# Two transformer blocks with modulation, top-k attention, gated convolution and feed-forwards

A Trainium2 kernel in raw Bass, and a series of changes to it. Each change is traced through the code, then its result is given.

Weights pass through numbered batches: the sync engine (SP) loads batch b into `RAW[b % 2]`, the scalar engine (ACT) copies a float32r high part into `WH` (`w_hi`), the vector engine (DVE) subtracts to get `WL` (`w_lo`), and the tensor engine (PE) forms each product from three matmuls and counts the stage in `pe_done`. During the 34 stages of ffn1, the 4 of wo_b and the 34 of ffn2, `mods` computes one of 72 modulation blocks per stage. For block m = j + m0, SP loads `MW[t]`, DVE accumulates into `MACC` in eight steps counted by `mod_s`, PE sums over partitions into `B[4 + t]` (`mod_done`), and ACT copies the sums to `MOD` (`mod_out`). The SBUF tensors of `ff`, `ld`, `a1` and `a2` reuse the same bytes, so `HH`, `MW`, `XIN`, `QA` and `TA` share one range. Only explicit semaphore waits order the engines and the loads.

## The inputs

The reference program's inputs, by name, type and shape:

~~~text
x: float32 [1, 512, 1024]
g_ffn1: float32 [1, 1024]
w1_gate: float32 [1, 1024, 2816]
w1_up: float32 [1, 1024, 2816]
w1_down: float32 [1, 2816, 1024]
g_mix: float32 [1, 1024]
w_in: float32 [1, 1024, 2416]
g_q_lat: float32 [1, 384]
g_kv_lat: float32 [1, 256]
w_uq: float32 [1, 384, 768]
w_ukv: float32 [1, 256, 1024]
w_out: float32 [1, 1024, 1024]
g_ffn2: float32 [1, 1024]
w2_gate: float32 [1, 1024, 2816]
w2_up: float32 [1, 1024, 2816]
w2_down: float32 [1, 2816, 1024]
g_final: float32 [1024]
c_2: float32 [1, 1024]
ctx_2: float32 [1, 256, 1024]
c_ctx_2: float32 [1024]
w_mod_2: float32 [1, 1024, 9216]
b_mod_2: float32 [1, 9216]
norm1_g_2: float32 [1, 1024]
norm2_g_2: float32 [1, 1024]
norm3_g_2: float32 [1, 1024]
ffn1_w_in_2: float32 [1, 1024, 5632]
ffn1_w_out_2: float32 [1, 2816, 1024]
w_in_2: float32 [1, 1024, 6656]
conv_w_2: float32 [1, 3, 1024]
q_norm_g_2: float32 [1, 128]
k_norm_g_2: float32 [1, 128]
w_branch_conv_2: float32 [1, 1024, 1024]
w_branch_attn_2: float32 [1, 1024, 1024]
w_out_2: float32 [1, 1024, 1024]
ffn2_w_in_2: float32 [1, 1024, 5632]
ffn2_w_out_2: float32 [1, 2816, 1024]
final_g_2: float32 [1024]
~~~

## The kernel

This version passes the check below. Parts that the changes do not touch are left out, as marked.

~~~python
import concourse.bass as bass
from concourse import mybir
from contextlib import ExitStack
P = 128
F32 = mybir.dt.float32
F32R = mybir.dt.float32r
ACT = mybir.ActivationFunctionType
ALU = mybir.AluOpType
AX = mybir.AxisListType
ds = bass.ds
T, TC, D, DFF = 512, 256, 1024, 2816
KD = D // P
CHUNKS = (8, 8, 6)
HMAX = max(CHUNKS)
SLOT = 16 * P
EPS = 1e-6
NMOD = 9
NEG = -1e30
NT = T // P
HA, HB = 8, 8
HC, KVC, TK = 8, 2, T + TC
IDX_HEADS, TOPK = 16, 128
W_IN_TILES = ([("qi", j, 640 + j * P) for j in range(8)] + [("misc", 0, None), ("kv", 0, 512)]
              + [("qa", j, j * P) for j in range(4)] + [("lat", j, 1744 + j * P) for j in range(5)])
MISC = ((1664, 64, 0), (2384, 32, 64), (1728, 16, 96))
assert sum(CHUNKS) * P == DFF
VEC = {}
# ... lines 28 to 33 left out
NVEC = _at
class Count:
    def __init__(self, sem):
        self.sem, self.n, self.turn = sem, 0, 0
    def inc(self, ins):
        self.n += 1
        return ins.then_inc(self.sem, 1)
    def settle(self, eng, ins):
        self.inc(ins)
        eng.wait_ge(self.sem, self.turn + self.n)
def build(nc, inp, out):
    ctx = ExitStack()
    with ctx:
        def sb(name, shape, dt=F32, st=ctx):
            return st.enter_context(nc.sbuf_tensor(name, shape, dt))
        def sem(name):
            return ctx.enter_context(nc.semaphore(name))
        X = sb("X", [P, KD, T])
        NH = sb("NH", [P, KD, T + TC], F32R)
        NL = sb("NL", [P, KD, T + TC], F32R)
        RAW = [sb(f"RAW{s}", [P, SLOT]) for s in range(2)]
        WH = [sb(f"WH{s}", [P, SLOT], F32R) for s in range(2)]
        WL = [sb(f"WL{s}", [P, SLOT], F32R) for s in range(2)]
# ... lines 57 to 59 left out
        SA = sb("SA", [P, 2, T + TC])
        VA = sb("VA", [P, 2, T + TC])
        RB = sb("RB", [P, T])
        CV2 = sb("CV2", [P, KD, 2])
        MOD = sb("MOD", [P, NMOD * KD, 2])
        NM, DEN = sb("NM", [P, 4]), sb("DEN", [P, 4])
        GS = sb("GS", [P, 5, KD])
        HG = sb("HG", [P, 3, KD])
        ff = ExitStack()
        HH = sb("HH", [P, HMAX, T + TC], F32R, ff)
        HL = sb("HL", [P, HMAX, T + TC], F32R, ff)
        CX = sb("CX", [P, KD, TC], F32, ff)
        MW = [sb(f"MW{s}", [P, KD, P], F32, ff) for s in range(2)]
        ff.close()
        ld = ExitStack()
        XIN = sb("XIN", [P, T // P, D], F32, ld)
        ld.close()
        a1 = ExitStack()
        QA = sb("QA", [P, 4, T], F32, a1)
        KA = sb("KA", [P, T], F32, a1)
        KPE = sb("KPE", [P, T], F32, a1)
        VAP = sb("VAP", [P, NT, 2, P], F32, a1)
        BIAS = sb("BIAS", [P, NT - 1, T], F32, a1)
        CM = sb("CM", [P, T], F32, a1)
        TB = sb("TB", [P, 2, T], F32, a1)
        PERM = sb("PERM", [P, 4, P], F32, a1)
        M8 = sb("M8", [P, 8], F32, a1)
        early = ExitStack()
        QI = sb("QI", [P, 8, T], F32, early)
        KI = sb("KI", [P, T], F32, early)
        CQ = sb("CQ", [P, 5, T], F32, early)
        TA = sb("TA", [P, 2, T], F32, early)
        WI = sb("WI", [P, NT, IDX_HEADS], F32, early)
        early.close()
        VB = sb("VB", [P, NT, HB, P], F32, a1)
        QB, KB = sb("QB", [P, 4, T], F32, a1), sb("KB", [P, 4, T], F32, a1)
        PT = sb("PT", [P, NT * 8 * P], F32, a1)
        a1.close()
        a2 = ExitStack()
        M = sb("M", [P, KD, T], F32, a2)
        GA = sb("GA", [P, KD, T], F32, a2)
        conv = ExitStack()
        YH, YL = sb("YH", [P, KD, T], F32R, conv), sb("YL", [P, KD, T], F32R, conv)
        conv.close()
        mix = ExitStack()
        MH, ML = sb("MH", [P, KD, T], F32R, mix), sb("ML", [P, KD, T], F32R, mix)
        mix.close()
        QT = sb("QT", [P, HC, T], F32, a2)
        KT = sb("KT", [P, KVC, TK], F32, a2)
        V2 = sb("V2", [P, TK // P, KVC * P], F32, a2)
        PT2 = sb("PT2", [P, TK // P, 4, P], F32, a2)
        TX = sb("TX", [P, 2, T], F32, a2)
        PX = sb("PX", [P, P], F32, a2)
        a2.close()
        PS = ctx.enter_context(nc.psum_tensor("PS", [P, 8 * 512], F32))
        B = [PS[:, i * 512:(i + 1) * 512] for i in range(8)]
        G, U, CG, CU = (B[0], B[2]), (B[1], B[3]), (B[4], B[6]), (B[5], B[7])
# ... lines 117 to 149 left out
        def vec(name, k=0):
            return vecs[:, VEC[name][0] + k:VEC[name][0] + k + 1]
        dmas = []
        def plan(n, d=2):
            dmas.extend([d] * n)
            return len(dmas) - n
        def plan_ffn():
            return [(plan(c), plan(KD // 2)) for c in CHUNKS]
        def loaded(b0, u, i=0):
            return i * 32 + 16 * sum(dmas[(b0 + u) % 2:b0 + u + 1:2])
# ... lines 160 to 169 left out
        NB = len(dmas)
        NF = DFF // P
# ... lines 172 to 175 left out
        NCTX = 5 * KD
        MACC = RB[:, :].rearrange("p (t v c) -> p t v c", t=2, v=2)
        def vectors(m0):
            return 2 if m0 < NCTX else 1
        def mod(i, k, v):
            return MOD[:, ds(k + i * KD, 1), v:v + 1].rearrange("p a b -> p (a b)")
        MODULATED = (("norm1", 1, 0), ("norm1", 1, 1), ("norm2", 4, 0), ("norm2", 4, 1), ("norm3", 7, 0))
        HALVED = ((2, 0), (2, 1), (8, 0))
        block = ctx.enter_context(nc.Block())
        def stage(eng, b0, n, straight=False):
            lead = n if straight else 2 if b0 == 0 else 0
            for j in range(lead):
                yield b0 + j, j, (b0 + j) % 2, (loaded(b0, j + 1) if b0 + j + 1 < len(dmas) else None)
            if lead < n:
                with eng.Fori(0, (n - lead) // 2) as i:
                    for u in range(lead, lead + 2):
                        yield i * 2 + (b0 + u), i * 2 + u, (b0 + u) % 2, i * 32 + loaded(b0, u + 1)
        def after(b, n):
            return None if isinstance(b, int) and b + n < 1 else b + n
        def wait(eng, s, value):
            if value is not None:
                eng.wait_ge(s, value)
# ... lines 198 to 205 left out
        def x_src(k):
            return X[:, k, :]
        def n_dst(k):
            return NH[:, k, 0:T], NL[:, k, 0:T]
# ... lines 210 to 218 left out
        ITEMS = [items_of(n) for n in range(10)]
        ITEM0 = [sum(len(x) for x in ITEMS[:n]) for n in range(11)]
        COPIED = [[h for h, t in enumerate(W_IN_TILES[2 * n:2 * n + 2]) if t[0] != "lat"] for n in range(10)]
        COPY0 = [sum(len(x) for x in COPIED[:n]) for n in range(11)]
        UNITS = [("b", h, q) for h in range(HB) for q in range(NT)] + [("a", h, q) for q in range(NT) for h in range(HA)]
        PER_GROUP = 8
        NG = len(UNITS) // PER_GROUP
# ... lines 226 to 232 left out
        def pt_of(u):
            kind, h, q = UNITS[u]
            if kind == "b":
                return PT[:, :].rearrange("p (h s q) -> p h s q", h=2, s=NT)[:, h % 2, 0:q + 1, q * P:(q + 1) * P]
            return PT[:, :].rearrange("p (s h q) -> p s h q", s=NT, h=8)[:, 0:q + 1, (h % 2) * 4 + h // 2, :]
        def heads_out(g, n):
            if g < 4:
                return n[:, 4 + g, 0:T]
            return n[:, 0:4, (g - 4) * P:(g - 3) * P]
        AHEAD = 3
        VF, SF = VA[:, :, :].rearrange("p a t -> p (a t)"), SA[:, :, :].rearrange("p a t -> p (a t)")
        def p_slot(u):
            return (VF[:, (u % 4) * T:(u % 4 + 1) * T] if u % 4 < 3 else SF[:, 2 * T:3 * T])
        def p_slot2(u):
            return (VA, SA)[u % 4 // 2][:, u % 2, :]
        def stat(t, u):
            return t[:, u % 4:u % 4 + 1]
        norm1 = Norm(x_src, KD, T, lambda k: vec("g_ffn1", k), n_dst, ready=lambda k: (tp_out, 25 + k))
        def stream_ready(stages):
            return lambda k: (psum_free, stages[-1][1] + k // 2 + 1)
# ... lines 253 to 260 left out
        def c_src(k):
            return CX[:, k, :]
        def c_dst(k):
            return NH[:, k, T:T + TC], NL[:, k, T:T + TC]
        def modulated(which, src, tok, dst, ready):
            i, v = MODULATED[which][1] - 1, MODULATED[which][2]
            return Norm(src, KD, tok, lambda k: GS[:, which, k:k + 1], dst,
                        shift=lambda k: MOD[:, i * KD + k, v:v + 1], ready=ready)
# ... lines 269 to 274 left out
        HN = [(q_b + j // 2, 0, j % 2, T, "q_norm", QT[:, j, :]) for j in range(HC)]
        HN += [(k_b, 0, j, T, "k_norm", KT[:, j, TC:TK]) for j in range(KVC)]
        HN += [(k_b, 1, j, TC, "k_norm", KT[:, j, 0:TC]) for j in range(KVC)]
        def hn_of(b):
            return [i for i, h in enumerate(HN) if h[0] == b]
        def hn_waves(b):
            return [hn_of(b)[w:w + 2] for w in range(0, len(hn_of(b)), 2)]
        def hn_bank(i):
            b, other, half, tok = HN[i][:4]
            return (G, U)[half][(b + other) % 2][:, 0:tok]
        UNITS2 = [(g, q, e) for g in range(KVC) for q in range(NT) for e in range(4)]
        @block.sync
        def _(sp):
# ... lines 288 to 290 left out
            def weights(w, k0, kn, c0, n):
                return w[k0 * P:(k0 + kn) * P, :].rearrange("(k p) n -> p k n", p=P)[:, :, ds(c0, n)]
            def mods(b0, j, s, m0):
                if m0 is None:
                    return
                t = (s + b0) % 2
                if m0 == M0["wo"]:
                    sp.wait_ge(at_o, NG)
                if not (isinstance(j, int) and j + m0 < 2):
                    sp.wait_ge(mod_s, j * KD + KD * (m0 - 1))
                sp.dma_start(MW[t][:, :, :], weights(inp["w_mod_2"][0], 0, KD, j * P + m0 * P, P))\
                    .then_inc(mod_loaded[t], 16)
            def gate_up(b0, n, wg, cg, wu, cu, m0=None):
                for b, j, s, _ in stage(sp, b0, n):
                    wait(sp, w_lo, after(b, -1))
                    raw = RAW[s][:, :].rearrange("p (h k c) -> p h k c", h=2, k=KD)
                    sp.dma_start(raw[:, 0], weights(wg, 0, KD, j * P + cg, P)).then_inc(w_loaded[s], 16)
                    sp.dma_start(raw[:, 1], weights(wu, 0, KD, j * P + cu, P)).then_inc(w_loaded[s], 16)
                    mods(b0, j, s, m0)
            def pairs(b0, n, w, k0, kn, c0, straight=False, m0=None):
                for b, j, s, _ in stage(sp, b0, n, straight):
                    wait(sp, w_lo, after(b, -1))
                    raw = RAW[s][:, 0:kn * 2 * P].rearrange("p (k c) -> p k c", k=kn)
                    h = kn // 2
                    sp.dma_start(raw[:, 0:h], weights(w, k0, h, j * (2 * P) + c0, 2 * P)).then_inc(w_loaded[s], 16)
                    sp.dma_start(raw[:, h:kn], weights(w, k0 + h, kn - h, j * (2 * P) + c0, 2 * P))\
                        .then_inc(w_loaded[s], 16)
                    mods(b0, j, s, m0)
            def ffn(stages, wg, cg, wu, cu, wd, last=False, m0=None):
                k0 = 0
                for c, (kn, (bg, bd)) in enumerate(zip(CHUNKS, stages)):
                    gate_up(bg, kn, wg, cg + k0 * P, wu, cu + k0 * P, m0)
                    m1 = None if m0 is None else m0 + kn
                    pairs(bd, KD // 2, wd, k0, kn, 0, last and c == 2, m1)
                    m0 = None if m0 is None else m1 + KD // 2
                    k0 += kn
            ffn(ffn1, inp["w1_gate"][0], 0, inp["w1_up"][0], 0, inp["w1_down"][0], m0=M0["ffn1"])
            w_in, w_uq, w_ukv = inp["w_in"][0], inp["w_uq"][0], inp["w_ukv"][0]
            for n in range(10):
                b = w_in_b + n
                s = b % 2
                sp.wait_ge(w_lo, b - 1)
                raw = RAW[s][:, :].rearrange("p (h k c) -> p h k c", h=2, k=KD)
                for half, (name, j, c) in enumerate(W_IN_TILES[2 * n:2 * n + 2]):
                    for c0, width, at in (MISC if name == "misc" else ((c, P, 0),)):
                        sp.dma_start(raw[:, half, :, at:at + width],
                                     w_in[:, c0:c0 + width].rearrange("(k p) n -> p k n", p=P)).then_inc(w_loaded[s], 16)
                if n == 0:
                    sp.wait_ge(pe_done, w_in_b)
                    sp.wait_ge(mod_s, KD * M0["wo"])
                    for dst, src in ((TA, "rope64"), (TB, "rope96"), (PERM, "perms")):
                        sp.dma_start(dst[:, :, :], inp[src]).then_inc(a_loaded, 16)
                    sp.dma_start(CM[:, :], inp["causal"]).then_inc(a_loaded, 16)
            s = v_b % 2
            sp.wait_ge(w_lo, v_b - 1)
            for k in range(2):
                sp.dma_start(RAW[s][:, k * 512:(k + 1) * 512].rearrange("p (h c) -> p h c", h=HB),
                             w_ukv[k * P:(k + 1) * P].rearrange("p (h c) -> p h c", h=HB)[:, :, 64:128])\
                    .then_inc(w_loaded[s], 16)
            for n in range(2):
# ... lines 351 to 354 left out
                             w_uq[:, n * 384:(n + 1) * 384].rearrange("(k p) n -> p k n", p=P)).then_inc(w_loaded[s], 16)
                for k in range(2):
                    sp.dma_start(RAW[s][:, 1152 + k * 256:1408 + k * 256].rearrange("p (h c) -> p h c", h=4),
                                 w_ukv[k * P:(k + 1) * P].rearrange("p (h c) -> p h c", h=HB)[:, 4 * n:4 * n + 4, 0:64])\
                        .then_inc(w_loaded[s], 16)
            pairs(wo_b, KD // 2, inp["w_out"][0], 0, KD, 0, m0=M0["wo"])
            ffn(ffn2, inp["w2_gate"][0], 0, inp["w2_up"][0], 0, inp["w2_down"][0], m0=M0["ffn2"])
            w1, w2, w_in2 = inp["ffn1_w_in_2"][0], inp["ffn2_w_in_2"][0], inp["w_in_2"][0]
            sp.wait_ge(pe_done, ffn3[0][0])
            sp.wait_ge(mod_s, KD * NMOD * KD)
            sp.dma_start(XIN[:, 0:2, :], inp["ctx_2"][0].rearrange("(t p) d -> p t d", p=P)).then_inc(ctx_loaded, 16)
            ffn(ffn3, w1, 0, w1, DFF, inp["ffn1_w_out_2"][0])
            gate_up(conv_b, KD, w_in2, D, w_in2, 2 * D)
            pairs(bg_b, KD // 2, w_in2, 0, KD, 0)
            gate_up(gc_b, KD, w_in2, 4608, inp["w_branch_conv_2"][0], 0)
            pairs(ga_b, KD // 2, w_in2, 0, KD, 4608 + D)
            sp.wait_ge(pe_done, ga_b)
            sp.dma_start(TX[:, :, :], inp["rope128"]).then_inc(b_loaded, 16)
            sp.dma_start(PX[:, :], inp["perms"][:, 0, :]).then_inc(b_loaded, 16)
            pairs(q_b, HC // 2, w_in2, 0, KD, 3072)
            pairs(k_b, 1, w_in2, 0, KD, 4096, True)
            pairs(v2_b, 1, w_in2, 0, KD, 4352, True)
            pairs(ba_b, KD // 2, inp["w_branch_attn_2"][0], 0, KD, 0)
            pairs(wo2_b, KD // 2, inp["w_out_2"][0], 0, KD, 0)
            ffn(ffn4, w2, 0, w2, DFF, inp["ffn2_w_out_2"][0], True)
            sp.wait_ge(tp_out, 32 * 2)
            sp.dma_start(out[0].rearrange("(t p) d -> p t d", p=P), XIN[:, :, :]).then_inc(out_s, 16)
            sp.wait_ge(out_s, 16)
        @block.tensor
        def _(pe):
            def transposes(src_of, no, first_waits):
                for t in range(32):
                    if t >= 4:
                        pe.wait_ge(tp_out, no * 32 + t - 3)
                    pe.transpose(B[t % 4][:, 0:P], src_of(t), ident[:, :]).then_inc(tp_done, 1)
            def norm(m, banks_free):
                for k in range(m.n):
                    if k == 0:
                        wait(pe, psum_free, banks_free)
                    pe.wait_ge(norm_sq, m.base + k + 1)
                    pe.matmul(B[7][:, 0:m.tok], ones[:, :], SA[:, k % 2, 0:m.tok],
                              start=k == 0, stop=k == m.n - 1).then_inc(norm_mm, 1)
            def begin(b):
                pe.wait_ge(w_lo, b + 1)
                wait(pe, psum_free, after(b, -1))
            def tile(outs, wt, xs, kn, ready=None):
                for k in range(kn):
                    if ready is not None:
                        pe.wait_ge(ready[0], ready[1] + k + 1)
                    wh, wl = wt(k)
                    for o, (xh, xl) in zip(outs, xs):
                        pe.matmul(o, wh, xh(k), start=k == 0, stop=False)
                        pe.matmul(o, wh, xl(k), start=False, stop=False)
                    for o, (xh, xl) in zip(outs, xs):
                        last = pe.matmul(o, wl, xh(k), start=False, stop=k == kn - 1)
                return last
            def part(h, l, a, b):
                return (lambda k: h[:, k, a:b]), (lambda k: l[:, k, a:b])
            def mods(b0, j, s, m0):
                if m0 is None:
                    return
                t = (s + b0) % 2
                pe.wait_ge(mod_s, j * KD + KD * (m0 + 1))
                wait(pe, mod_out, after(j + m0, -1))
                for v in range(vectors(m0)):
                    last = pe.matmul(B[4 + t][:, v:v + 1], MACC[:, t, v, :], ones[:, 0:1], start=True, stop=True)
                last.then_inc(mod_done, 1)
            def gate_up(b0, n, xs, banks, ready, m0=None, xu=None, ready_u=None):
                for b, j, s, _ in stage(pe, b0, n):
                    begin(b)
                    for half in range(2):
                        def wt(k):
                            c = (half * KD + k) * P
                            return WH[s][:, c:c + P], WL[s][:, c:c + P]
                        if half and xu:
                            last = tile(banks[half][s], wt, xu, KD, ready_u)
                        else:
                            last = tile(banks[half][s], wt, xs, KD, ready)
                    last.then_inc(pe_done, 1)
                    mods(b0, j, s, m0)
            def pairs(b0, n, xs, banks, kn, ready=None, straight=False, m0=None):
                for b, j, s, _ in stage(pe, b0, n, straight):
                    begin(b)
                    for half in range(2):
                        def wt(k):
                            c = (k * 2 + half) * P
                            return WH[s][:, c:c + P], WL[s][:, c:c + P]
                        last = tile(banks[half][s], wt, xs, kn, ready)
                    last.then_inc(pe_done, 1)
                    mods(b0, j, s, m0)
            xb = [[[G[s][:, :]] for s in range(2)], [[U[s][:, :]] for s in range(2)]]
            xcb = [[[G[s][:, :], CG[s][:, 0:TC]] for s in range(2)], [[U[s][:, :], CU[s][:, 0:TC]] for s in range(2)]]
            XS = [part(NH, NL, 0, T)]
            XCS = XS + [part(NH, NL, T, T + TC)]
            HS = [part(HH, HL, 0, T)]
            HCS = HS + [part(HH, HL, T, T + TC)]
            def ffn(stages, m, h0, xs, hs, banks, last=False, m0=None):
                for c, (kn, (bg, bd)) in enumerate(zip(CHUNKS, stages)):
                    gate_up(bg, kn, xs, banks, (norm_lo, m.low) if c == 0 else None, m0)
                    m1 = None if m0 is None else m0 + kn
                    pairs(bd, KD // 2, hs, banks, kn, (h_split, h0), last and c == 2, m1)
                    m0 = None if m0 is None else m1 + KD // 2
                    h0 += kn
            pe.wait_ge(c_loaded, 32)
            pe.wait_ge(x_loaded, 16)
            pe.wait_ge(c2_s, 2)
            transposes(lambda t: XIN[:, t // KD, (t % KD) * P:(t % KD + 1) * P], 0, None)
            norm(norm1, None)
            ffn(ffn1, norm1, H0["ffn1"], XS, HS, xb, m0=M0["ffn1"])
            norm(norm_mix, w_in_b)
            def items(n):
                for i, (kind, half, _) in enumerate(ITEMS[n], ITEM0[n]):
                    y = COPY0[n] + COPIED[n].index(half)
                    src = SA[:, y % 2, 0:T]
                    pe.wait_ge(rope_y, y + 1)
                    if i >= 2:
                        pe.wait_ge(rope_out, i - 1)
                    o = B[4 + i % 2]
                    if kind in ("wi", "va"):
                        for t in range(NT):
                            last = pe.transpose(o[:, t * P:(t + 1) * P], src[:, t * P:(t + 1) * P], ident[:, :])
                    else:
                        if kind == "twice":
                            pe.matmul(B[6 + i % 2][:, :], PERM[:, 1, :], src, start=True, stop=True)
                        p = {"rope": 0, "twice": 2, "kr": 3}[kind]
                        last = pe.matmul(o[:, :], PERM[:, p, :], src, start=True, stop=True)
                    last.then_inc(rope_mm, 1)
            for n in range(10):
# ... lines 483 to 486 left out
                    def wt(k):
                        c = (half * KD + k) * P
                        return WH[s][:, c:c + P], WL[s][:, c:c + P]
# ... lines 490 to 500 left out
            for q in range(1, NT):
                for h in range(IDX_HEADS):
# ... lines 503 to 505 left out
                    pe.matmul(B[n % 2][:, 0:(q + 1) * P], QI[r, h // 2, q * P:(q + 1) * P], KI[r, 0:(q + 1) * P],
                              start=True, stop=True).then_inc(ix_mm, 1)
                    n += 1
            begin(v_b)
# ... lines 510 to 552 left out
            def scores(u):
                if u >= 2:
                    pe.wait_ge(at_m, u - 1)
                q, k, keys = q_scores(u)
                pe.matmul(B[u % 2][:, 0:keys], q, k, start=True, stop=True).then_inc(at_s, 1)
            def turn(u):
                pe.wait_ge(at_r, u + 1)
# ... lines 560 to 564 left out
            def heads(g):
                pe.wait_ge(at_c, PER_GROUP * (g + 1))
                if g:
                    pe.wait_ge(at_o, g)
                if g < 2:
                    pe.wait_ge(pj_out, 4 * g + 4)
                first = True
                if g < 4:
                    for h in range(2):
                        for t in range(NT):
                            last = pe.matmul(B[4][:, t * P:T], VB[:, t, 2 * g + h, :],
                                             PT[:, :].rearrange("p (h s q) -> p h s q", h=2, s=NT)[:, h, t, t * P:T],
                                             start=first, stop=h == 1 and t == NT - 1)
                            first = False
                else:
                    for t in range(g - 3):
                        for h in range(2):
                            last = pe.matmul(B[4][:, :], VAP[:, t, h, :], PT[:, (t * 8 + h * 4) * P:(t * 8 + h * 4 + 4) * P],
                                             start=first, stop=h == 1 and t == g - 4)
                            first = False
                last.then_inc(at_v, 1)
# ... lines 586 to 644 left out
                    def wt(k):
                        c = (k * 2 + half) * P
                        return WH[s][:, c:c + P], WL[s][:, c:c + P]
# ... lines 648 to 713 left out
            norm(norm_x3, ffn4[0][0])
            ffn(ffn4, norm_x3, H0["ffn4"], XS, HS, xb, True)
            norm(norm_out, NB)
            pe.wait_ge(norm_x, norm_out.base + KD)
            transposes(lambda t: X[:, t % KD, (t // KD) * P:(t // KD + 1) * P], 1, None)
        @block.scalar
        def _(act):
            def split(s, at, b):
                act.wait_ge(w_loaded[1 - s], at)
                wait(act, pe_done, after(b, 0))
                act.activation(WH[1 - s][:, :], RAW[1 - s][:, :], ACT.Copy).then_inc(w_hi, 1)
            def norm(m):
                for k in range(m.n):
                    act.wait_ge(*m.ready(k))
                    if k >= 2:
                        act.wait_ge(norm_mm, m.base + k - 1)
                    act.activation(SA[:, k % 2, 0:m.tok], m.src(k), ACT.Square).then_inc(norm_sq, 1)
                act.wait_ge(norm_mm, m.base + m.n)
                act.activation(RB[:, 0:m.tok], B[7][:, 0:m.tok], ACT.Sqrt, bias=eps[:, :],
                               scale=1.0 / (m.n * P)).then_inc(norm_rms, 1)
                if m.dst:
                    for k in range(m.n):
                        act.wait_ge(norm_x, m.base + k + 1)
                        act.activation(m.dst(k)[0], VA[:, k % 2, 0:m.tok], ACT.Copy).then_inc(norm_hi, 1)
            def mods(b0, j, s, m0):
                if m0 is None:
                    return
                t = (s + b0) % 2
                act.wait_ge(mod_done, j + (m0 + 1))
                nv = vectors(m0)
                act.activation(MOD[:, ds(j + m0, 1), 0:nv].rearrange("p a b -> p (a b)"), B[4 + t][:, 0:nv], ACT.Copy)\
                    .then_inc(mod_out, 1)
            def gate_up(b0, n, tok, m0=None, func=ACT.Silu):
                for b, j, s, at in stage(act, b0, n):
                    split(s, at, b)
                    act.wait_ge(pe_done, b + 1)
                    wait(act, psum_free, after(b, -1))
                    if tok > T:
                        act.activation(SA[:, s, T:tok], CG[s][:, 0:tok - T], func)
                    act.activation(SA[:, s, 0:T], G[s][:, :], func).then_inc(gate_done, 1)
                    mods(b0, j, s, m0)
            def only_split(b0, n, straight=False, m0=None):
                for b, j, s, at in stage(act, b0, n, straight):
                    if at is not None:
                        split(s, at, b)
                    mods(b0, j, s, m0)
            def ffn(stages, tok, last=False, m0=None):
                for c, (kn, (bg, bd)) in enumerate(zip(CHUNKS, stages)):
                    gate_up(bg, kn, tok, m0)
                    m1 = None if m0 is None else m0 + kn
                    only_split(bd, KD // 2, last and c == 2, m1)
                    m0 = None if m0 is None else m1 + KD // 2
            act.wait_ge(w_loaded[0], loaded(0, 0))
            act.activation(WH[0][:, :], RAW[0][:, :], ACT.Copy).then_inc(w_hi, 1)
            act.wait_ge(c2_s, 2)
            act.wait_ge(c_loaded, 32)
            for v, name in enumerate(("c", "c_ctx")):
                last = act.activation(CV2[:, :, v], vecs[:, VEC[name][0]:VEC[name][0] + KD], ACT.Silu)
            last.then_inc(act_s, 1)
            norm(norm1)
            ffn(ffn1, T, m0=M0["ffn1"])
            norm(norm_mix)
            for n in range(10):
                b = w_in_b + n
                split(b % 2, loaded(b, 1), b)
                for i, half in enumerate(COPIED[n], COPY0[n]):
                    if i == COPY0[n]:
                        act.wait_ge(pe_done, b + 1)
                    if i >= 2:
                        done = [ITEM0[m] + len([x for x in ITEMS[m] if x[1] <= h]) for m in range(10) for h in COPIED[m]]
                        act.wait_ge(rope_mm, done[i - 2])
                    act.activation(SA[:, i % 2, 0:T], (G, U)[half][b % 2][:, :], ACT.Copy).then_inc(rope_y, 1)
            norm(norm_q)
            norm(norm_kv)
# ... lines 788 to 796 left out
            def project(n):
                b = pj_b + n
                split(b % 2, loaded(b, 1), b)
                for i in range(4):
                    act.wait_ge(pj_mm, 4 * n + i + 1)
                    if 4 * n + i >= 2:
                        act.wait_ge(pj_sw, 4 * n + i - 1)
                    act.activation(SF[0:96, (i % 2) * T:(i % 2 + 1) * T], B[6][0:96, :], ACT.Copy).then_inc(pj_y, 1)
            def exp(u):
                act.wait_ge(at_m, u + 1)
                keys = (UNITS[u][2] + 1) * P
                p = p_slot(u)[:, 0:keys]
                act.activation(p, p, ACT.Exp, bias=stat(NM, u), accum_out=stat(DEN, u))\
                    .then_inc(at_e, 1)
# ... lines 811 to 818 left out
            def heads(g):
                act.wait_ge(at_v, g + 1)
                o = heads_out(g, NH)
                i = B[4][:, :] if g < 4 else B[4][:, :].rearrange("p (h q) -> p h q", h=4)
                act.activation(o, i, ACT.Copy).then_inc(at_h, 1)
            for u in range(-AHEAD, len(UNITS)):
                if u + AHEAD in (0, 16):
# ... lines 826 to 873 left out
            def turned2(u):
                n = u // 4
                for x in range(2):
# ... lines 877 to 879 left out
                    act.activation(PT2[:, 3 * x:3 * x + 3, u % 4, :],
                                   B[4 + (2 * u + x) % 3][:, 0:3 * P].rearrange("p (t q) -> p t q", q=P),
                                   ACT.Copy).then_inc(at2_c, 1)
            def heads2(n):
                act.wait_ge(at2_v, n + 1)
                g, q = n // NT, n % NT
                act.activation(NH[:, g * 4:g * 4 + 4, q * P:(q + 1) * P],
                               B[7][:, :].rearrange("p (h q) -> p h q", h=4), ACT.Copy).then_inc(at2_h, 1)
            for u in range(1 - AHEAD, len(UNITS2)):
                if u + AHEAD - 1 < len(UNITS2):
# ... lines 890 to 901 left out
        def _(dve):
            own = Count(dve_s)
            def split(s, b):
                dve.wait_ge(w_hi, b + 2)
                dve.tensor_tensor(WL[1 - s][:, :], RAW[1 - s][:, :], WH[1 - s][:, :].bitcast(F32),
                                  ALU.subtract).then_inc(w_lo, 1)
            def norm(m):
                dve.wait_ge(norm_rms, m.no + 1)
                own.settle(dve, dve.reciprocal(RB[:, 0:m.tok], RB[:, 0:m.tok]))
                def low(k):
                    dve.wait_ge(norm_hi, m.low + k + 1)
                    h, l = m.dst(k)
                    dve.tensor_tensor(l, VA[:, k % 2, 0:m.tok], h.bitcast(F32), ALU.subtract).then_inc(norm_lo, 1)
                for k in range(m.n):
                    if m.dst and k >= 2:
                        dve.wait_ge(norm_lo, m.low + k - 1)
                    o = VA[:, k % 2, 0:m.tok] if m.dst else m.src(k)
                    ins = dve.scalar_tensor_tensor(out=o, in0=m.src(k), scalar=m.gain(k), in1=RB[:, 0:m.tok],
                                                   op0=ALU.mult, op1=ALU.mult)
                    if m.shift:
                        own.settle(dve, ins)
                        ins = dve.tensor_scalar(o, o, m.shift(k), None, ALU.add)
                    ins.then_inc(norm_x, 1)
                    if m.dst and k:
                        low(k - 1)
                if m.dst:
                    low(m.n - 1)
            def mods(b0, j, s, m0):
                if m0 is None:
                    return
                t = (s + b0) % 2
                dve.wait_ge(mod_loaded[t], j * 8 + (8 * (m0 - t) + 16))
                wait(dve, mod_done, after(j + m0, -1))
                for k in range(KD):
                    if k:
                        dve.wait_ge(mod_s, j * KD + (KD * m0 + k))
                    for v in range(vectors(m0)):
                        o = MACC[:, t, v, :]
                        if k:
                            last = dve.scalar_tensor_tensor(out=o, in0=MW[t][:, k, :], scalar=CV2[:, k, v:v + 1],
                                                            in1=o, op0=ALU.mult, op1=ALU.add)
                        else:
                            last = dve.tensor_scalar(o, MW[t][:, k, :], CV2[:, k, v:v + 1], None, ALU.mult)
                    last.then_inc(mod_s, 1)
            def gate_up(b0, n, tok, g0, h0, m0=None):
                for b, j, s, at in stage(dve, b0, n):
                    mods(b0, j, s, m0)
                    split(s, b)
                    dve.wait_ge(gate_done, j + (g0 + 1))
                    wait(dve, h_split, after(j + h0, -1))
                    if tok > T:
                        dve.tensor_tensor(VA[:, s, T:tok], SA[:, s, T:tok], CU[s][:, 0:tok - T], ALU.mult)
                    dve.tensor_tensor(VA[:, s, 0:T], SA[:, s, 0:T], U[s][:, :], ALU.mult).then_inc(psum_free, 1)
            def down(b0, tok, by, by_ctx, straight=False, m0=None):
                for b, j, s, at in stage(dve, b0, KD // 2, straight):
                    mods(b0, j, s, m0)
                    if at is not None:
                        split(s, b)
                    dve.wait_ge(pe_done, b + 1)
                    dve.wait_ge(psum_free, b)
                    for half, bank in enumerate((G, U)):
                        if tok > T:
                            o = CX[:, ds(j * 2 + half, 1), :].rearrange("p a t -> p (a t)")
                            dve.scalar_tensor_tensor(out=o, in0=(CG, CU)[half][s][:, 0:tok - T],
                                                     scalar=by_ctx(j * 2 + half), in1=o, op0=ALU.mult, op1=ALU.add)
                        o = X[:, ds(j * 2 + half, 1), :].rearrange("p a t -> p (a t)")
                        last = dve.scalar_tensor_tensor(out=o, in0=bank[s][:, :], scalar=by(j * 2 + half), in1=o,
                                                        op0=ALU.mult, op1=ALU.add)
                    last.then_inc(psum_free, 1)
            def ffn(stages, tok, name, by, by_ctx=None, last=False):
                g0, h0, m0 = G0[name], H0[name], M0.get(name)
                for c, (kn, (bg, bd)) in enumerate(zip(CHUNKS, stages)):
                    gate_up(bg, kn, tok, g0, h0, m0)
                    m1 = None if m0 is None else m0 + kn
                    down(bd, tok, by, by_ctx, last and c == 2, m1)
                    m0 = None if m0 is None else m1 + KD // 2
                    g0, h0 = g0 + kn, h0 + kn
            def transposed(no, dst_of):
                for t in range(32):
                    dve.wait_ge(tp_done, no * 32 + t + 1)
                    dve.tensor_copy(dst_of(t), B[t % 4][:, 0:P]).then_inc(tp_out, 1)
            dve.memset(ones[:, :], 1.0).then_inc(c2_s, 1)
            dve.wait_ge(c2_s, 1)
            dve.memset(eps[:, :], EPS).then_inc(c2_s, 1)
            dve.wait_ge(c_loaded, 32)
            dve.wait_ge(w_hi, 1)
            dve.tensor_tensor(WL[0][:, :], RAW[0][:, :], WH[0][:, :].bitcast(F32), ALU.subtract).then_inc(w_lo, 1)
            transposed(0, lambda t: X[:, t % KD, (t // KD) * P:(t // KD + 1) * P])
            norm(norm1)
            dve.wait_ge(act_s, 1)
            ffn(ffn1, T, "ffn1", lambda t: 0.5)
            norm(norm_mix)
            dve.wait_ge(a_loaded, 64)
# ... lines 995 to 1036 left out
            for q in range(1, NT):
                keys = (q + 1) * P
                acc = BIAS[:, q - 1, 0:keys]
                for h in range(IDX_HEADS):
# ... lines 1041 to 1043 left out
                    dve.scalar_tensor_tensor(out=acc, in0=SA[:, n % 2, 0:keys], scalar=WI[:, q, h:h + 1],
                                             in1=acc if h else CM[:, (NT - 1 - q) * P:T],
                                             op0=ALU.mult, op1=ALU.add).then_inc(ix_acc, 1)
                    n += 1
            def select():
# ... lines 1049 to 1068 left out
            def project(n):
                b = pj_b + n
                split(b % 2, b)
                for i in range(4):
# ... lines 1073 to 1077 left out
                    own.settle(dve, dve.tensor_tensor(QB[0:96, i, :], B[4][0:96, :], TB[0:96, 1, :], ALU.mult))
                    dve.tensor_tensor(QB[0:96, i, :], QB[0:96, i, :], RB[0:96, :], ALU.add).then_inc(pj_out, 1)
                    dve.wait_ge(pj_out, 4 * n + i + 1)
                dve.sem_inc(psum_free, 1)
            def masked(u):
# ... lines 1083 to 1090 left out
                own.settle(dve, dve.tensor_tensor_reduce(out=p_slot(u)[:, 0:keys], in0=B[u % 2][:, 0:keys], in1=bias,
                                                         scale=scale, scalar=3 * NEG * 1e7, op0=ALU.add, op1=ALU.max,
                                                         accum_out=nm))
                dve.tensor_scalar(nm, nm, -1.0, None, ALU.mult).then_inc(at_m, 1)
            def normalised(u):
                keys = (UNITS[u][2] + 1) * P
                d = stat(DEN, u)
                dve.wait_ge(at_e, u + 1)
                own.settle(dve, dve.reciprocal(d, d))
                p = p_slot(u)[:, 0:keys]
                dve.tensor_scalar(p, p, d, None, ALU.mult).then_inc(at_r, 1)
            def heads(g):
                dve.wait_ge(at_h, g + 1)
                i = B[4][:, :] if g < 4 else B[4][:, :].rearrange("p (h q) -> p h q", h=4)
                dve.tensor_tensor(heads_out(g, NL), i, heads_out(g, NH).bitcast(F32), ALU.subtract).then_inc(at_o, 1)
# ... lines 1106 to 1115 left out
                    masked(u + AHEAD)
                if u >= 0:
                    if u % PER_GROUP == 1 and u > 1:
                        heads(u // PER_GROUP - 1)
                    if u < 32:
                        next(selection, None)
                        if u % 2:
                            next(selection, None)
            heads(NG - 1)
            down(wo_b, T, lambda t: 1.0, None, m0=M0["wo"])
            norm(norm2)
            ffn(ffn2, T, "ffn2", lambda t: 0.5)
            dve.wait_ge(mod_out, NMOD * KD)
            c = VEC["b_mod"][0]
            for v, n in enumerate((NMOD * KD, NCTX)):
                own.settle(dve, dve.tensor_tensor(MOD[:, 0:n, v], MOD[:, 0:n, v], vecs[:, c:c + n], ALU.add))
            for n, (name, i, v) in enumerate(MODULATED):
                own.inc(dve.scalar_tensor_tensor(out=GS[:, n, :], in0=MOD[:, i * KD:(i + 1) * KD, v], scalar=1.0,
                                                 in1=vecs[:, VEC[name][0]:VEC[name][0] + KD], op0=ALU.add,
                                                 op1=ALU.mult))
            for n, (i, v) in enumerate(HALVED):
                own.settle(dve, dve.tensor_scalar(HG[:, n, :], MOD[:, i * KD:(i + 1) * KD, v], 0.5, None, ALU.mult))
            norm(norm_final)
            for t in range(2 * KD):
                dve.wait_ge(ctx_tp, t + 1)
# ... lines 1141 to 1143 left out
            norm(norm_c1)
            ffn(ffn3, T + TC, "ffn3", lambda t: HG[:, 0, ds(t, 1)], lambda t: HG[:, 1, ds(t, 1)])
            norm(norm_x2)
            norm(norm_c2)
            dve.wait_ge(norm_lo, norm_c2.low + KD)
            dve.memset(VA[:, :, 0:T + 2], 0.0).then_inc(conv_s, 1)
            for b, j, s, at in stage(dve, conv_b, KD):
                split(s, b)
                dve.wait_ge(gate_done, j + (G0["conv"] + 1))
                dve.wait_ge(conv_s, j * 3 + 1)
                dve.tensor_tensor(VA[:, s, 1:T + 1], SA[:, s, 0:T], U[s][:, :], ALU.mult).then_inc(psum_free, 1)
                dve.wait_ge(psum_free, b + 1)
                o = M[:, ds(j, 1), :].rearrange("p a t -> p (a t)")
                for tap in range(3):
                    w = vecs[:, ds(j + (VEC["conv"][0] + tap * KD), 1)]
                    src = VA[:, s, tap:tap + T]
                    if tap == 0:
# ... lines 1161 to 1242 left out
            for b, j, s, at in stage(dve, ba_b, KD // 2, True):
# ... lines 1244 to 1249 left out
                for half in range(2):
                    dve.wait_ge(dve_s, own.n)
                    last = dve.tensor_tensor(VA[:, half, 0:T], VA[:, half, 0:T], M[:, 2 * j + half, :], ALU.add)
                last.then_inc(psum_free, 1)
# ... lines 1254 to 1268 left out
            def ffn(stages, tok, g0):
                for kn, (bg, bd) in zip(CHUNKS, stages):
                    hidden(bg, kn, tok, g0)
                    g0 += kn
# ... lines 1273 to 1297 left out
def _constants():
    import numpy as np
    f32 = np.float32
    def rope(dim):
        inv = f32(10000.0) ** (-np.arange(0, dim, 2, dtype=f32) / f32(dim))
        ang = (np.arange(T, dtype=f32)[:, None] * inv[None, :]).T
        return np.cos(ang), np.sin(ang)
    c, s = rope(64)
    rope64 = np.stack([np.tile(c, (4, 1)), np.concatenate([-s, s, -s, s])], 1)
# ... lines 1307 to 1328 left out
_WEIGHTS = ["x", "w1_gate", "w1_up", "w1_down", "w_in", "w_uq", "w_ukv", "w_out", "w2_gate", "w2_up", "w2_down",
            "ctx_2", "w_mod_2", "ffn1_w_in_2", "ffn1_w_out_2", "w_in_2", "w_branch_conv_2", "w_branch_attn_2", "w_out_2",
            "ffn2_w_in_2", "ffn2_w_out_2"]
_OUT = (1, 512, 1024)
def kernel(**inputs):
# ... lines 1334 to 1341 left out
    for name, a in given.items():
        arrays[f"in_{name}"] = a
        aps[name] = nc.dram_tensor(f"in_{name}", a.shape, mybir.dt.from_np(a.dtype), kind="ExternalInput").ap()
    out = nc.dram_tensor("out_0", _OUT, F32, kind="ExternalOutput").ap()
# ... lines 1346 to 1349 left out
~~~

## The check

Each version is built for the chip and then run in the instruction-level simulator with its race detector on. The run must end, and the outputs must be finite and agree with the reference within bounds. A version can fail by a data race (a PSUM bank conflict among them), a semaphore race, a deadlock, NaN or inf, wrong values, a read of memory that it has not written, or a refusal by the build. The simulator fills memory that was never written with NaN and refuses most reads of bytes that still belong to an earlier tile.

## Change 1, to the kernel above

~~~diff
--- before.py
+++ after.py
@@ -361,7 +361,6 @@
             ffn(ffn2, inp["w2_gate"][0], 0, inp["w2_up"][0], 0, inp["w2_down"][0], m0=M0["ffn2"])
             w1, w2, w_in2 = inp["ffn1_w_in_2"][0], inp["ffn2_w_in_2"][0], inp["w_in_2"][0]
             sp.wait_ge(pe_done, ffn3[0][0])
-            sp.wait_ge(mod_s, KD * NMOD * KD)
             sp.dma_start(XIN[:, 0:2, :], inp["ctx_2"][0].rearrange("(t p) d -> p t d", p=P)).then_inc(ctx_loaded, 16)
             ffn(ffn3, w1, 0, w1, DFF, inp["ffn1_w_out_2"][0])
             gate_up(conv_b, KD, w_in2, D, w_in2, 2 * D)
@@ -945,8 +944,8 @@
                     last.then_inc(mod_s, 1)
             def gate_up(b0, n, tok, g0, h0, m0=None):
                 for b, j, s, at in stage(dve, b0, n):
+                    split(s, b)
                     mods(b0, j, s, m0)
-                    split(s, b)
                     dve.wait_ge(gate_done, j + (g0 + 1))
                     wait(dve, h_split, after(j + h0, -1))
                     if tok > T:
@@ -954,9 +953,9 @@
                     dve.tensor_tensor(VA[:, s, 0:T], SA[:, s, 0:T], U[s][:, :], ALU.mult).then_inc(psum_free, 1)
             def down(b0, tok, by, by_ctx, straight=False, m0=None):
                 for b, j, s, at in stage(dve, b0, KD // 2, straight):
-                    mods(b0, j, s, m0)
                     if at is not None:
                         split(s, b)
+                    mods(b0, j, s, m0)
                     dve.wait_ge(pe_done, b + 1)
                     dve.wait_ge(psum_free, b)
                     for half, bank in enumerate((G, U)):
~~~

The sync engine no longer waits on mod_s before loading ctx_2 into XIN, and the vector engine's gate_up and down now run split ahead of mods. Two things are to be checked: whether pe_done at ffn3[0][0] alone orders every earlier access to the bytes of XIN[:, 0:2, :] before that load, and whether the w_hi count split awaits can be reached without the same stage's mods.

`HH` and `XIN` both start the reused range. `XIN[:, 0:2, :]` takes 2*1024*4 = 8192 bytes, inside `HH` (8*768*4 = 24576). `MW` begins at 24576 + 24576 + 8192 = 57344, so the dropped count guarded none of these bytes. PE reads `HH` in ffn2's `pairs` behind `h_split`, and `pe_done` reaches `ffn3[0][0]` with the last of those matmuls; the Trainium skill's TensorE page has MATMULs complete in program order. `QA` held the same bytes in attention, and SP passed `sp.wait_ge(at_o, NG)` before. The load is ordered.

In stage b, `split` waits for `w_hi` at b + 2. ACT's increment needs `pe_done` at b, batch b + 1 loaded, and ACT's `mods` of stage b - 1, which DVE's stage b - 1 fed. SP needs `w_lo` at b and `mod_s` through stage b - 2.

In ffn2's last stage, batch b + 1 is ffn3's first, and SP waits for `pe_done` at b + 1 and `w_lo` at b. PE's tiles there need `w_lo` b + 1, `psum_free` b - 1 and the `mods` of stage b - 1, all from earlier DVE stages. No awaited count needs the same stage's `mods`.

Verdict: it passes the check.

Result: the version passed the check.

## Change 2, to the kernel above

~~~diff
--- before.py
+++ after.py
@@ -460,6 +460,7 @@
             pe.wait_ge(c2_s, 2)
             transposes(lambda t: XIN[:, t // KD, (t % KD) * P:(t % KD + 1) * P], 0, None)
             norm(norm1, None)
+            pe.wait_ge(act_s, 1)
             ffn(ffn1, norm1, H0["ffn1"], XS, HS, xb, m0=M0["ffn1"])
             norm(norm_mix, w_in_b)
             def items(n):
@@ -740,8 +741,7 @@
                     return
                 t = (s + b0) % 2
                 act.wait_ge(mod_done, j + (m0 + 1))
-                nv = vectors(m0)
-                act.activation(MOD[:, ds(j + m0, 1), 0:nv].rearrange("p a b -> p (a b)"), B[4 + t][:, 0:nv], ACT.Copy)\
+                act.activation(MOD[:, ds(j + m0, 1), :].rearrange("p a b -> p (a b)"), B[4 + t][:, 0:2], ACT.Copy)\
                     .then_inc(mod_out, 1)
             def gate_up(b0, n, tok, m0=None, func=ACT.Silu):
                 for b, j, s, at in stage(act, b0, n):
~~~

The tensor engine now waits on act_s before ffn1, and the scalar engine's mods always copies two columns of B[4 + t] into MOD instead of vectors(m0) columns. Two things are to be checked: whether column 1 of B[4 + t] holds written, finite data in stages where only column 0 is computed, and whether the extra entries of MOD[:, :, 1] reach no result.

The `mods` blocks start at m0 = 0, 8, 12, 20, 24, 30, 34, 38, 46, 50, 58, 62, 68, all even, so t is the parity of m = j + m0. `vectors(m0)` is 2 while m0 < 40, so both columns are computed for m = 0 to 45. m = 44 leaves column 1 of `B[4]` written, and m = 45 that of `B[5]`. From m = 46 PE writes column 0 alone with `start=True`, which by the Trainium skill's PSUM page clears bits and not data; unwritten bytes stay readable by ScalarE. ffn2 runs at tok = T, so its tiles are read from `G` and `U`, banks 0 to 3. Column 1 keeps its finite sums.

The new entries are `MOD[:, 46:72, 1]`. The bias addition covers 0:NCTX, or 0:40, of column 1. With v = 1, `MODULATED` takes i = 1 and 4, its shifts take i = 0 and 3, and `HALVED` takes i = 2: entries 0 to 39 only. The kernel before the change passes without writing the new entries, so no line left out depends on them. The `act_s` wait closes no circle, since ACT increments it before its `norm1`, whose `norm_sq` counts PE has already awaited.

Verdict: it passes the check.

Result: the version passed the check.

## Change 3, on top of change 1

~~~diff
--- before.py
+++ after.py
@@ -337,7 +337,6 @@
                                      w_in[:, c0:c0 + width].rearrange("(k p) n -> p k n", p=P)).then_inc(w_loaded[s], 16)
                 if n == 0:
                     sp.wait_ge(pe_done, w_in_b)
-                    sp.wait_ge(mod_s, KD * M0["wo"])
                     for dst, src in ((TA, "rope64"), (TB, "rope96"), (PERM, "perms")):
                         sp.dma_start(dst[:, :, :], inp[src]).then_inc(a_loaded, 16)
                     sp.dma_start(CM[:, :], inp["causal"]).then_inc(a_loaded, 16)
@@ -953,9 +952,9 @@
                     dve.tensor_tensor(VA[:, s, 0:T], SA[:, s, 0:T], U[s][:, :], ALU.mult).then_inc(psum_free, 1)
             def down(b0, tok, by, by_ctx, straight=False, m0=None):
                 for b, j, s, at in stage(dve, b0, KD // 2, straight):
+                    mods(b0, j, s, m0)
                     if at is not None:
                         split(s, b)
-                    mods(b0, j, s, m0)
                     dve.wait_ge(pe_done, b + 1)
                     dve.wait_ge(psum_free, b)
                     for half, bank in enumerate((G, U)):
~~~

The sync engine no longer waits on mod_s before loading TA, TB, PERM and CM, and the vector engine's down again runs mods ahead of split. Two things are to be checked: whether pe_done at w_in_b orders all of ffn1's MW reads before loads into shared bytes, and whether mods and split, now ordered differently in gate_up and down, always find their awaited counts reachable.

In `a1`, the tensors from `QA` to `M8` take 30752 bytes; `QI`, `KI` and `CQ` add 16384 + 2048 + 10240, so `TA` covers 59424 to 63520. `MW[1]` starts at 2*24576 + 8192 + 4096 = 61440, inside `TA`. ffn1 has 34 stages, so the wait is for `pe_done` at 34, and the last block, m = 33, uses `MW[1]`.

PE's stage 33 adds that count after its tiles and ahead of its own `mods`. The tiles needed `w_lo` 34 and, through PE's previous `mods`, `mod_s` 264. DVE supplies both in its stage 32: `mods`, then `split`. Nothing PE awaited comes from DVE's stage 33, where `MW[t][:, k, :]` is read from k = 0 on. SP can therefore write `TA` over weights that DVE is still reading: a data race on `MW[1]`.

The counts themselves are reachable. `mods` in `down` awaits a load that SP issues behind `w_lo` b - 1 and `mod_s` of stage b - 2; `split` awaits `w_hi` b + 2, which needs `pe_done` b and the previous stage's `mods`. Execution gets as far as the unordered load.

Verdict: it fails with a data race.

Result: the version failed with a data race.

~~~text
RaceCondition: Single-core race (core 0)
WRITE(TA) without proper synchronization with prior op READ(MW1) which is DVE instruction #659, but this WRITE is only synchronized with DVE instructions through #655. The current op is SDMA packets on HWDGE queue of SP (qSPDynamicHW) engines 0,1,2,3,4,5,6,7,8,9,10,11,12,13,14,15 (#107 on engine 0).
Prior Instruction I-12808 : DVE TensorScalarPtr out=[dt.float32@RB_set+384:[[512, 128], [1, 128]]] in=[dt.float32@MW1_set:[[1024, 128], [1, 128]], dt.float32@CV2_set+1:[[16, 128], [1, 1]]] op0=AluOpType.mult reverse0=False op1=AluOpType.bypass reverse1=False apply_transpose=False is_tensor_scalar_addr=False is_scalar_tensor_tensor=False is_tensor_tensor_scan=False negate_second_output=False  update:S[mod_s]++1
[cut]
~~~

## Change 4, to the kernel above

~~~diff
--- before.py
+++ after.py
@@ -430,8 +430,9 @@
                             last = tile(banks[half][s], wt, xu, KD, ready_u)
                         else:
                             last = tile(banks[half][s], wt, xs, KD, ready)
+                        if half == 0:
+                            mods(b0, j, s, m0)
                     last.then_inc(pe_done, 1)
-                    mods(b0, j, s, m0)
             def pairs(b0, n, xs, banks, kn, ready=None, straight=False, m0=None):
                 for b, j, s, _ in stage(pe, b0, n, straight):
                     begin(b)
@@ -440,8 +441,9 @@
                             c = (k * 2 + half) * P
                             return WH[s][:, c:c + P], WL[s][:, c:c + P]
                         last = tile(banks[half][s], wt, xs, kn, ready)
+                        if half == 0:
+                            mods(b0, j, s, m0)
                     last.then_inc(pe_done, 1)
-                    mods(b0, j, s, m0)
             xb = [[[G[s][:, :]] for s in range(2)], [[U[s][:, :]] for s in range(2)]]
             xcb = [[[G[s][:, :], CG[s][:, 0:TC]] for s in range(2)], [[U[s][:, :], CU[s][:, 0:TC]] for s in range(2)]]
             XS = [part(NH, NL, 0, T)]
~~~

The tensor engine's mods moves from after the pe_done increment to between the two halves of each stage, in gate_up and pairs. Two things are to be checked: whether the mod_s and mod_out counts it awaits are reachable before the stage's own pe_done increment, and whether every earlier reader of B[4 + t], notably attention before wo_b, has finished when mods writes there.

PE in stage b, block m, awaits `mod_s` at 8*(m + 1) and `mod_out` at m - 1. DVE runs `mods` in its stage b, needing `MW[t]` loaded and `mod_done` at m - 1. To arrive there it finished stage b - 1, which needs `gate_done` or `pe_done` of that stage, so `pe_done` at b and no more. SP's load for m needs `w_lo` b - 1 and `mod_s` 8*(m - 1). ACT's copy for m - 2 lies in its stage b - 2. All these counts come before PE's increment for stage b.

In ffn1 and ffn2 the tiles use `G` and `U`, banks 0 to 3, so a `start=True` in bank 4 or 5 touches neither half's sums, and `mod_out` at m - 1 shows that ACT has copied m - 2 from the same bank. Before wo_b, PE's last `heads` waits for `at_c` at 8*8 = 64, then adds `at_v`. ACT's copy of `B[4]` adds `at_h`, and DVE's read of it adds `at_o`. DVE's `heads(NG - 1)` precedes the steps that raise `mod_s` from 272 to 280, which PE awaits and which need `MW[0]`, loaded by SP behind `at_o` at 8. Every attention reader is finished by then.

Verdict: it passes the check.

Result: the version passed the check.

## Change 5, to the kernel above

~~~diff
--- before.py
+++ after.py
@@ -1122,13 +1122,13 @@
                         if u % 2:
                             next(selection, None)
             heads(NG - 1)
-            down(wo_b, T, lambda t: 1.0, None, m0=M0["wo"])
+            down(wo_b, T, lambda t: 1.0, None)
             norm(norm2)
             ffn(ffn2, T, "ffn2", lambda t: 0.5)
             dve.wait_ge(mod_out, NMOD * KD)
             c = VEC["b_mod"][0]
-            for v, n in enumerate((NMOD * KD, NCTX)):
-                own.settle(dve, dve.tensor_tensor(MOD[:, 0:n, v], MOD[:, 0:n, v], vecs[:, c:c + n], ALU.add))
+            for v in range(2):
+                own.settle(dve, dve.tensor_tensor(MOD[:, :, v], MOD[:, :, v], vecs[:, c:c + NMOD * KD], ALU.add))
             for n, (name, i, v) in enumerate(MODULATED):
                 own.inc(dve.scalar_tensor_tensor(out=GS[:, n, :], in0=MOD[:, i * KD:(i + 1) * KD, v], scalar=1.0,
                                                  in1=vecs[:, VEC[name][0]:VEC[name][0] + KD], op0=ALU.add,
~~~

The vector engine's down for wo_b no longer receives m0, and the bias addition now covers all NMOD * KD entries of both MOD columns. Two things are to be checked: whether mod_s still reaches every count that the engines wait for from wo_b onward, and whether every entry of MOD[:, :, 1] has been written before the addition reads it.

DVE's 34 `mods` calls in ffn1 bring `mod_s` to 34*8 = 272, and `M0["wo"]` is 34. In the four wo_b stages SP, PE and ACT still run `mods`; DVE, with m0 None, returns at once. In the first stage PE adds `pe_done`, then waits for `mod_s` at 8*(34 + 1) = 280. ACT has split, bringing `w_hi` to wo_b + 2, and waits for `mod_done` at 35, which PE adds only past its wait.

DVE completes the first stage, and in the second its `split` waits for `w_hi` at wo_b + 3, ACT's next split. DVE's next `mod_s` increments lie in ffn2, behind the rest of `down` and `norm(norm2)`. DVE waits for ACT, ACT for PE, PE for DVE. SP halts too, in its third wo_b stage, at 2*8 + 8*33 = 280.

For `MOD`, blocks from m0 = 46 have `vectors(m0)` of 1, so ACT never writes entries 46 to 71 of column 1, and the wider addition would read 26 unwritten entries. It stands behind `dve.wait_ge(mod_out, NMOD * KD)`, past the circle, so the deadlock is met first.

Verdict: it deadlocks.

Result: the version deadlocked.

~~~text
DeadlockException: Deadlock detected!
simulate(): machine quiescent with 6 timeline(s) still parked — deadlock:
  Core 0: DVE waits for ACT, ACT waits for PE, PE waits for DVE.
  The program has branches, so an instruction said to be still to come may never run.
  Core 0: DVE is stuck at I-14190 (TensorTensor, kernel.py:906): w_hi (Sem102) is 49 and must be >= 50. ACT I-10390 (Activation, kernel.py:724) adds 1 on each pass of its loop, and ACT is stuck in that loop at I-17840; 56 more instructions would add to it.
  Core 0: ACT is stuck at I-17840 (FusedRegOps, just before kernel.py:744): mod_done (Sem117) is 34 and must be >= 35. PE I-4254 (Matmult, kernel.py:420) would add 1, but comes 2 instructions after I-4251, where PE is stuck; 13 more instructions would add to it.
[cut]
~~~
